# A change to a kernel

A Trainium2 kernel in raw Bass. Each change is traced through the code before it is run; then its result is given, and at the end why.

## The inputs

From the reference program:

~~~python
D_MODEL = 1024
BATCH = 1
SEQ = 512
DEPTH = 1
SB_HEADS = 16
SB_HEAD_DIM = 64
SB_WIDTH = SB_HEADS * SB_HEAD_DIM
RET_HEADS = 4
RET_QK_DIM = 256
RET_V_DIM = 2 * RET_QK_DIM
RET_QK_WIDTH = RET_HEADS * RET_QK_DIM
RET_V_WIDTH = RET_HEADS * RET_V_DIM
N_BRANCH = 2
BLOCK = 128
D_FF = -(-8 * D_MODEL // (3 * 256)) * 256
ROPE_BASE = 10000.0
EPS = 1e-6
N_MOD = 6
IN_SPLITS = (SB_WIDTH, 2 * SB_WIDTH, 3 * SB_WIDTH,
             3 * SB_WIDTH + RET_QK_WIDTH,
             3 * SB_WIDTH + 2 * RET_QK_WIDTH,
             3 * SB_WIDTH + 2 * RET_QK_WIDTH + RET_V_WIDTH,
             3 * SB_WIDTH + 2 * RET_QK_WIDTH + 2 * RET_V_WIDTH)
IN_WIDTH = 3 * SB_WIDTH + 2 * RET_QK_WIDTH + 2 * RET_V_WIDTH + N_BRANCH * D_MODEL
MEM_LEN = 256
MIX_WIDTH = D_MODEL
GDN_HEADS = 4
GDN_HEAD_DIM = 128
GDN_WIDTH = GDN_HEADS * GDN_HEAD_DIM
CFM_WIDTH = MIX_WIDTH - GDN_WIDTH
GDN_SHORT_CONV = 4
CHUNK = 64
CFM_KERNEL = 31
XATTN_HEADS = 4
D_FF_2 = 2816
FFN_CONV = 3
def setup_inputs(seed=0):
    out = dict(first_inputs(seed))
    for name, value in second_inputs(seed + 1).items():
        if name != "x":
            out[name + "_2"] = value
    return out
def setup_inputs(seed=0):
    import zlib
    import numpy as np
    out = dict(_drawn_inputs(seed))
    spreads = {}
    factors = {'g_norm1': 3.233,
     'b_branch': 8.0,
     'g_norm2': 3.221,
     'cfm_ln_b_2': 4.643,
     'ffn_conv_b_2': 3.966,
     'cfm_dw_b_2': 2.728}
    for name, (base, spread) in spreads.items():
        noise = np.random.default_rng([zlib.crc32(name.encode()), seed]).standard_normal(out[name].shape)
        drawn = base * np.exp(spread * noise) if base else spread * noise
        out[name] = jnp.asarray(drawn.astype(out[name].dtype))
    for name, factor in factors.items():
        out[name] = (out[name] * factor).astype(out[name].dtype)
    return out
~~~

## The kernel

This version passes the check below. Parts that the changes do not touch are left out, as marked.

~~~python
from contextlib import ExitStack, contextmanager
import numpy as np
import concourse.bass as bass
from concourse import mybir
F32 = mybir.dt.float32
F32R = mybir.dt.float32r
BF16 = mybir.dt.bfloat16
ALU = mybir.AluOpType
ACT = mybir.ActivationFunctionType
AX = mybir.AxisListType
P = 128
D = 1024
KT = D // P
T = 512
NB = T // P
EPS = 1e-6
UNIT = 1024
RING = 4
AHEAD = RING - 1
# ... lines 20 to 28 left out
MEM = 256
GDN_H = 4
CONV_G = 4
CONV_C = 31
# ... lines 33 to 42 stand in the diff
TRI = sum(TRI_W)
TRI_ORDER = (0, 1, 3, 2)
class At:
    def __init__(self, c, i=None, m=0):
        self.c, self.i, self.m = c, i, m
    def __add__(self, k):
        return At(self.c + k, self.i, self.m)
    def val(self):
        return self.c if self.i is None else self.i * self.m + self.c
    def slot(self, n):
        assert self.m % n == 0
        return self.c % n
    def div(self, n):
        assert self.m % n == 0
        return At(self.c // n, self.i, self.m // n)
class Count:
    def __init__(self, eng, sem):
        self.eng, self.sem, self.at = eng, sem, At(0)
    def own(self, ins):
        ins.then_inc(self.sem, 1)
        self.at = self.at + 1
        self.eng.wait_ge(self.sem, self.at.val())
    def next(self, n=1):
        self.at = self.at + n
        self.eng.wait_ge(self.sem, self.at.val())
    def skip(self, n=1):
        self.at = self.at + n
@contextmanager
def loop(eng, n, counts):
    start = [c.at.c for c, _ in counts]
    with eng.Fori(0, n) as i:
        for (c, per), s in zip(counts, start):
            c.at = At(s, i, per)
        yield i
        for (c, per), s in zip(counts, start):
            assert c.at.c == s + per, (str(c.sem), c.at.c - s, per)
    for (c, per), s in zip(counts, start):
        c.at = At(s + n * per)
# ... lines 81 to 89 left out
AB, CFM, KVQ, GATE = 0, 1, 9, 21
LEVELS = 7
# ... lines 92 to 97 left out
def starts(table):
    out, at = {}, 0
# ... lines 100 to 103 left out
U0, N_UNITS = starts(PHASES)
# ... lines 105 to 128 left out
def build_program(nc, dram):
    ctx = ExitStack()
    with ctx:
        base = nc.sbuf_base
        at = [(base + 31) // 32 * 32]
        def put(name, shape, dt=F32, where=None):
            size = int(np.prod(shape[1:])) * (2 if dt == BF16 else 4)
            size = (size + 31) // 32 * 32
            offset = at[0] if where is None else where
            if where is None:
                at[0] += size
            return nc.alloc_sbuf_tensor_at(name, list(shape), dt, offset=offset), offset + size
# ... lines 141 to 146 left out
        x_at = at[0]
# ... lines 148 to 168 left out
        sqacc = fixed("sqacc", (P, T))
        sqt = fixed("sqt", (P, T))
        tn = fixed("tn", (P, 2, T))
        over = at[0]
        def overlay(start, *specs):
# ... lines 174 to 177 left out
            assert o <= nc.sbuf_usable_end, (specs, o - nc.sbuf_usable_end)
            return out, o
        gate_t = tn
        (ada0, adac0), _ = overlay(over, ("ada0", (P, 4, UNIT), F32), ("adac0", (P, 2, UNIT), F32))
        qk_at = [norm_at, norm_at + T * 4, norm_at + 2 * T * 4, norm_at + 3 * T * 4]
        qt_hi, qt_lo, kt_hi, kt_lo = [put(n, (P, T), F32R, where=o)[0]
# ... lines 184 to 196 left out
        assert o2 <= o1
# ... lines 198 to 206 left out
        (qkvf, sgate, cfin, cfy, gb, gbt, egr, kb, kdec, bt, dect, xt3, gcols), _ = overlay(
            over, ("qkvf", (P, 12, T), F32), ("sgate", (P, GDN_H, T), F32), ("cfin", (P, CFM_T, T + CONV_C - 1), F32),
            ("cfy", (P, CFM_T, T), F32), ("gb", (P, T), F32), ("gbt", (P, NB, 36), F32), ("egr", (P, GDN_H, T), F32),
            ("kb", (P, GDN_H * T), F32), ("kdec", (P, GDN_H * T), F32), ("bt", (P, NB, T), F32), ("dect", (P, NB, T), F32),
            ("xt3", (P, T), F32), ("gcols", (P, 4, 16), F32))
        kf, vf, qf = qkvf[:, 0:4, :], qkvf[:, 4:8, :], qkvf[:, 8:12, :]
        abx, abt = kb[:, 0:T], kb[:, T:2 * T]
        xt = [sqacc[:], sqt[:], gb[:], xt3[:]]
# ... lines 215 to 220 stand in the diff
            over, ("memf", (P, KT, MEM), F32), ("mem_hi", (P, KT, MEM), F32R), ("mem_lo", (P, KT, MEM), F32R),
            ("yv", (P, KT, T), F32), ("kmt", (P, KT, MEM), F32), ("vm", (P, 2, D), F32), ("qx", (P, KT, T), F32),
# ... lines 223 to 226 left out
        ht2 = sqt
        (g_hi, g_lo), _ = overlay(over, ("g_hi", (P, FT, T), F32R), ("g_lo", (P, FT, T), F32R))
        (yv2,), _ = overlay(x_at, ("yv2", (P, KT, T), F32))
        acc = ctx.enter_context(nc.psum_tensor("acc", [P, 2 * T], F32))
        aux = ctx.enter_context(nc.psum_tensor("aux", [P, 6 * T], F32))
# ... lines 232 to 237 left out
        raw_loaded = [sem(f"raw_loaded{s}") for s in range(RING)]
        hi_ready, lo_ready, unit_used = sem("hi_ready"), sem("lo_ready"), sem("unit_used")
        acc_free = [sem("acc_free0"), sem("acc_free1")]
        S = {n: sem(n) for n in (
# ... lines 242 to 246 left out
            "hs_ready", "hrecip_ready", "tap_ready", "tap_used", "normed", "norm_hi", "x_ready",
# ... lines 248 to 251 left out
            "resid_ready", "hidden_f", "hidden_hi", "hidden",
            "mem_loaded", "nega_ready", "ab_ready", "gb_ready", "gb_turned", "gbt_ready", "gc_done", "egc_ready", "gc_seen",
# ... lines 254 to 260 stand in the diff
            "km_ready", "vm_ready", "qx_ready", "xs_done", "xmax_ready", "px_ready", "pxn_ready", "px_turned",
            "pxt_ready", "xo_hi_ready", "xo_ready", "conv0_ready", "conv2_ready", "silu2_ready",
# ... lines 263 to 267 left out
        def _(sp_):
            def load(u):
                s = u.slot(RING)
                if u.i is not None or u.c >= RING:
                    sp_.wait_ge(lo_ready, (u + (1 - RING)).val())
# ... lines 273 to 286 left out
            for u in range(RING):
# ... lines 288 to 292 left out
            load_units(RING, U0["sb_out"] + 4)
# ... lines 294 to 319 left out
        def _(pool):
            step = Count(pool, S["pool_step"])
            rsq, used = Count(pool, S["rsq_ready"]), Count(pool, S["rsq_used"])
            def add_square(k):
                rsq.next()
                if k:
                    used.own(nc.gpsimd.tensor_tensor(sqacc[:], sqacc[:], tn[:, k % 2, :], ALU.add))
# ... lines 327 to 332 left out
            def split_lo(u):
                s = u.slot(RING)
                pool.wait_ge(hi_ready, (u + 1).val())
                nc.gpsimd.tensor_tensor(w_lo[s][:], raw[s][:], w_hi[s][:].bitcast(F32),
                                        ALU.subtract).then_inc(lo_ready, 1)
            def split_units(first, end):
                with pool.Fori(0, (end - first) // RING) as i:
                    for j in range(RING):
                        split_lo(At(first + j, i, RING))
            split_units(0, U0["gdn_in"])
            def next_phase(first, end):
                for j in range(AHEAD):
                    split_lo(At(first + j))
                add_squares()
                split_lo(At(first + AHEAD))
                split_units(first + RING, end)
            tap_used = Count(pool, S["tap_used"])
            pool_taps, added = list(POOL_TAPS), [0]
            def cfm_taps(m):
                for _ in range(min(m, len(pool_taps))):
                    n, j = pool_taps.pop(0)
# ... lines 354 to 375 stand in the diff
            for k in range(KT):
                split_lo(At(U0["kv"] + AHEAD + k))
                if k:
                    add_square(k - 1)
            split_lo(At(U0["kv"] + AHEAD + KT))
            add_square(KT - 1)
            split_units(U0["kv"] + AHEAD + KT + 1, U0["up"])
            next_phase(U0["up"], NU)
        @block.scalar
        def _(act):
            step = Count(act, S["act_step"])
            own = {n: Count(act, S[n]) for n in S}
            def f(out, in_, func=ACT.Copy, **kw):
                return nc.scalar.activation(out, in_, func, **kw)
            def split_hi(u):
                if u.i is None and u.c >= NU:
                    return
                s = u.slot(RING)
                act.wait_ge(raw_loaded[s], (u.div(RING).val() + 1) * 16)
                if u.i is not None or u.c >= RING:
                    act.wait_ge(unit_used, (u + (1 - RING)).val())
                f(w_hi[s][:], raw[s][:]).then_inc(hi_ready, 1)
            def root(scale):
                own["stat_ready"].next()
                own["root_ready"].own(f(rcol[:, 0:NB], rs[:, 0:NB], ACT.Sqrt, scale=scale, bias=eps[:, 0:1]))
            def norm_hi(shift):
                for k in range(KT):
                    own["normed"].next()
                    own["norm_hi"].own(f(x_hi[:, k, :], tn[:, k % 2, :], ACT.Identity,
                                         bias=mod[:, shift * KT + k:shift * KT + k + 1]))
            def square_tile(k):
                if k >= 3:
                    own["rsq_used"].next()
                own["rsq_ready"].own(f(tn[:, k % 2, :] if k else sqacc[:], resid[:, k, :], ACT.Square))
            def scaled_tile(k, gain):
                own["res_ready"].next()
                own["norm_hi"].own(f(x_hi[:, k, :], resid[:, k, :], scale=gain[:, k:k + 1]))
# ... lines 413 to 550 left out
            with act.Fori(0, 2) as i:
                for n in range(4):
                    split_hi(At(U0["out"] + n + AHEAD, i, 4))
            root(1.0 / D)
            norm_hi(3)
            with loop(act, FT // 2, [(own["gate_ready"], 2), (own["hidden_f"], 2), (own["hidden_hi"], 2)]) as i:
                for n in range(2):
                    u, t = At(U0["ff_in"] + 2 * n, i, 4), At(2 * n)
                    split_hi(u + AHEAD)
# ... lines 560 to 562 left out
                    split_hi(u + 1 + AHEAD)
# ... lines 564 to 567 left out
            for j in range(24):
                split_hi(At(U0["ff_out"] + j + AHEAD))
# ... lines 570 to 572 left out
                if j in next_hi:
                    k = next_hi[j]
                    own["res_ready"].next()
                    own["norm_hi"].own(f(x_hi[:, k, :], resid[:, k, :], scale=gain1[:, k:k + 1]))
            f(sqt[:], resid[:, KT - 1, :], ACT.Square).then_inc(S["sq_ready"], 1)
            own["stat_ready"].next()
            step.own(f(rcol[:, 0:NB], rs[:, 1:2 * NB:2], ACT.Sqrt, scale=1.0 / D, bias=eps[:, 1:2]))
            own["root_ready"].own(f(rcol[:, NB:2 * NB], rs[:, 0:2 * NB:2], ACT.Sqrt, scale=1.0 / D, bias=eps[:, 0:1]))
# ... lines 581 to 584 left out
            def flat(x):
                return x.rearrange("p k n -> p (k n)")
            taps, made = list(POOL_TAPS), [0]
# ... lines 588 to 601 stand in the diff
            dt, logits = cols[0:GDN_H, C0["dt_bias"]:C0["dt_bias"] + 1], tn[:, 1, :]
            step.own(f(gb[32:32 + GDN_H, :], logits[32:32 + GDN_H, :], ACT.Sigmoid))
            step.own(f(abx[0:GDN_H, :], logits[0:GDN_H, :], ACT.Identity, bias=dt))
            step.own(f(abt[0:GDN_H, :], logits[0:GDN_H, :], ACT.Abs, bias=dt))
            step.own(f(abt[0:GDN_H, :], abt[0:GDN_H, :], ACT.Exp, scale=-1.0))
            own["ab_ready"].own(f(abt[0:GDN_H, :], abt[0:GDN_H, :], ACT.Ln, bias=1.0))
            def cfm_gate(n):
                split_hi(g0 + CFM + 2 * n + AHEAD)
# ... lines 610 to 615 stand in the diff
                                       aux[:, c * T:(c + 1) * T].rearrange("p (h n) -> p h n", h=GDN_H), ACT.Exp))
            def decays(c):
                own["gc_masked"].next()
                for h in range(GDN_H):
                    ins = f(dect[:, c, h * P:(h + 1) * P], aux[:, c * T + h * P:c * T + (h + 1) * P], ACT.Exp,
                            bias=ngc[:, c * 4 + h:c * 4 + h + 1])
                    (step if h < 3 else own["dec_ready"]).own(ins)
            for n in range(3):
                cfm_gate(n)
            own["gc_done"].next()
# ... lines 626 to 636 stand in the diff
            for k in range(3 * GDN_H):
                u, t, y = g0 + KVQ + k, t0 + KVQ + k, qkvf[:, k, :]
                split_hi(u + AHEAD)
                own["scaled"].next()
                last = C0["gdn_conv"] + (k + 1) * CONV_G - 1
                own["tap_made"].own(f(y, bank(t), scale=cols[:, last:last + 1]))
                cfm_taps(EARLY_POOL)
# ... lines 644 to 649 left out
            for n in range(GDN_H):
                split_hi(g0 + GATE + n + AHEAD)
                own["logits_ready"].next()
                step.own(f(sgate[:, n, :], sgate[:, n, :], ACT.Silu))
                cfm_taps(EARLY_POOL)
                if n == 0:
                    roots_of_heads()
            for c in range(NB):
# ... lines 658 to 668 stand in the diff
            for c in range(NB):
                own["vnew_done"].next()
                own["vnew_ready"].own(f(solve[:, 2 + c % 2, :], aux[:, T:2 * T]))
                if c + 1 < NB:
                    w_turned(c + 1)
                cfm_taps(1)
                own["o_done"].next()
                own["o_ready"].own(f(vf[:, :, c * P:(c + 1) * P],
                                     aux[:, 3 * T:4 * T].rearrange("p (h n) -> p h n", h=GDN_H)))
                cfm_taps(2)
            own["osq_ready"].own(f(kdec[:], flat(vf), ACT.Square))
            cfm_taps(len(taps))
            own["ostat_done"].next()
            own["groot_ready"].own(f(rcol[:, 0:16], aux[:, 4 * T:4 * T + 16], ACT.Sqrt, bias=eps[:, 0:1], scale=1.0 / P))
            own["cfc_ready"].next()
            own["cfsq_ready"].own(f(kb[:], flat(cfy[:, :, :]), ACT.Square))
            for k in range(GDN_H):
                if k == 2:
                    root(1.0 / (CFM_T * P))
                own["on_ready"].next()
                own["norm_hi"].own(f(x_hi[:, k, :], vf[:, k, :]))
            for k in range(CFM_T):
                own["cfn_ready"].next()
                step.own(f(cfy[:, k, :], cfy[:, k, :], ACT.Silu, bias=cols[:, C0["ln_b"] + k:C0["ln_b"] + k + 1]))
                own["norm_hi"].own(f(x_hi[:, GDN_H + k, :], cfy[:, k, :]))
            split_hi(At(U0["mix_out"] + AHEAD))
            act.wait_ge(S["mem_loaded"], 16)
            own["memsq_ready"].own(f(msq, flat(memf[:, :, :]), ACT.Square))
            for n in range(1, 4):
                split_hi(At(U0["mix_out"] + n + AHEAD))
            own["memstat_done"].next()
            own["memroot_ready"].own(f(rcol[:, 0:2], aux[:, 4 * T:4 * T + 2], ACT.Sqrt, scale=1.0 / D, bias=eps[:, 0:1]))
            for n in range(4, 6):
                split_hi(At(U0["mix_out"] + n + AHEAD))
            own["memn_ready"].next()
            own["mem_hi_ready"].own(f(mem_hi[:], memf[:]))
            for n in range(6, 8):
                split_hi(At(U0["mix_out"] + n + AHEAD))
# ... lines 707 to 728 left out
            XSC = (KT // XH * P) ** -0.5
            def exps(h):
                own["xmax_ready"].next()
                for t in range(NB):
                    ins = f(px[:, h % 2, t, :], aux[:, (h % 2) * 2 * T + t * MEM:(h % 2) * 2 * T + (t + 1) * MEM], ACT.Exp,
                            scale=XSC, bias=xcols[:, h % 2, 0, t:t + 1], accum_out=xcols[:, h % 2, 1, t:t + 1])
# ... lines 735 to 773 left out
        def _(dve):
# ... lines 775 to 796 left out
            ready.own(V.tensor_copy(ident_b[:], sm["ident"]))
# ... lines 798 to 920 left out
            with loop(dve, RET_H, [(own["recip_ready"], 1), (own["rs_ready"], 1), (step, 10 + 3 + 6 + 1 + 1 + 16), (own["qk_rot"], 2), (own["ada_used"], 8), (own["ada1_loaded"], 16 * KT),
# ... lines 922 to 931 left out
                for j in range(NB):
                    a, w = TRI_AT[j], TRI_W[j]
                    ins = V.tensor_tensor(rsc[:, a:a + w], aux[:, a:a + w], decay[:, 0:w], ALU.mult)
# ... lines 935 to 1003 left out
            for n in range(KT):
# ... lines 1005 to 1016 left out
                elif not last:
# ... lines 1018 to 1021 left out
                    else:
                        V.tensor_tensor(sqacc[:], sqacc[:], sqt[:], ALU.add).then_inc(S["sq_ready"], 1)
# ... lines 1024 to 1037 left out
            def flat(x):
                return x.rearrange("p k n -> p (k n)")
# ... lines 1040 to 1059 left out
            def normed_residual(y, gain, x_gain):
# ... lines 1061 to 1067 left out
                def low(k):
                    own["norm_hi"].next()
                    own["x_ready"].own(V.tensor_tensor(x_lo[:, k, :], tn[:, k % 2, :], x_hi[:, k, :].bitcast(F32),
                                                       ALU.subtract))
                for k in range(KT):
                    own["normed"].own(V.scalar_tensor_tensor(tn[:, k % 2, :], resid[:, k, :], x_gain[:, k:k + 1], rs,
# ... lines 1074 to 1081 left out
            step.own(V.memset(cfin[:, :, 0:CONV_C - 1], 0.0))
            take_rs()
            dve.wait_ge(unit_used, U0["gdn_in"] + 1)
            evict(tn[:, 1, :], t0, own["logits_ready"])
# ... lines 1086 to 1089 left out
            taps = list(DVE_TAPS)
            def cfm_taps(m):
                for _ in range(min(m, len(taps))):
                    n, j = taps.pop(0)
                    x, w, y = cfin[:, n, j:j + T], param("cfm_conv", n * CONV_C + j), cfy[:, n, :]
                    if j == 0:
# ... lines 1096 to 1108 stand in the diff
                    own["gb_ready"].own(V.tensor_scalar(gb[0:GDN_H, :], abx[0:GDN_H, :], nega[0:GDN_H, 0:1], None, ALU.mult))
                if n >= 2:
                    cfm_taps(2)
                dve.wait_ge(unit_used, U0["gdn_in"] + CFM + 2 * n + 2)
                step.own(V.tensor_tensor(bank(t + 1), bank(t + 1), rs_sb, ALU.mult))
                own["gate_ready"].next()
                own["cfin_ready"].own(V.tensor_tensor(cfin[:, n, CONV_C - 1:], bank(t + 1), gate_t[:, n % 2, :], ALU.mult))
# ... lines 1116 to 1123 stand in the diff
            step.own(V.tensor_tensor(bg.rearrange("p (c h) -> p c h", c=NB), gbt[:, :, 32:36],
                                     egc.rearrange("p (c h) -> p c h", c=NB), ALU.mult))
            cfm_taps(1)
            cfm_tile(3)
            cfm_taps(2)
# ... lines 1129 to 1131 left out
            def beta_k(c):
                b = c % 2
                own["beta_row"].next()
                own["kb_ready"].own(V.tensor_tensor(kb[:].rearrange("p (h n) -> p h n", h=GDN_H)[:, :, c * P:(c + 1) * P],
                                                    kf[:, :, c * P:(c + 1) * P], heads(aux[:, b * T:(b + 1) * T]), ALU.mult))
            def lower(c):
                b = 2 + c
# ... lines 1139 to 1144 stand in the diff
                b = 2 + c
                own["kv_turned"].next()
                own["kv_token"].own(V.tensor_tensor(vf[:, :, c * P:(c + 1) * P], heads(aux[:, b * T:(b + 1) * T]),
                                                    spread(gbt[:, c, 32:36]), ALU.mult))
            def token_k(c):
                b, cc = 2 + c % 2, slice(c * T, (c + 1) * T)
                own["kv_turned"].next()
                k = heads(aux[:, b * T:(b + 1) * T])
                step.own(V.tensor_tensor(heads(kb[:, cc]), k, spread(bg[:, c * 4:c * 4 + 4]), ALU.mult))
                own["kv_token"].own(V.tensor_tensor(heads(kdec[:, cc]), k,
                                                    heads(dect[:, c, :])[:, :, P - 1:P].broadcast_to([P, GDN_H, P]),
                                                    ALU.mult))
            def conv_tile(k):
                t, y = t0 + KVQ + k, qkvf[:, k, :]
                dve.wait_ge(unit_used, U0["gdn_in"] + KVQ + k + 1)
                own["scaled"].own(V.tensor_tensor(bank(t), bank(t), rs_sb, ALU.mult))
                cfm_taps(1)
                own["tap_made"].next()
                for d in range(1, CONV_G):
                    w = param("gdn_conv", k * CONV_G + CONV_G - 1 - d)
                    ins = V.scalar_tensor_tensor(y[:, d:], bank(t)[:, 0:T - d], w, y[:, d:], ALU.mult, ALU.add)
                    (step if d < CONV_G - 1 else own["conv_ready"]).own(ins)
                free(t)
            for k in range(GDN_H):
                conv_tile(k)
                cfm_taps(1)
# ... lines 1171 to 1174 left out
            own["k_normed"].own(V.tensor_tensor(flat(kf), flat(kf), aux[:, 0:4 * T], ALU.mult))
# ... lines 1176 to 1179 left out
            beta_k(2)
            beta_k(3)
# ... lines 1182 to 1193 stand in the diff
            def gate_tile(n):
                dve.wait_ge(unit_used, U0["gdn_in"] + GATE + n + 1 if n < GDN_H - 1 else U0["gdn_in"] + 28)
                evict(sgate[:, n, :], t0 + GATE + n, own["logits_ready"])
            def norm_q(n):
# ... lines 1198 to 1215 stand in the diff
                own["zs_ready"].own(V.tensor_tensor(heads(solve[:, n % 2, :]), heads(aux[:, (n % 2) * T:(n % 2 + 1) * T]),
                                                    repeat(halves[:, 1 + n // NB, :]), ALU.mult))
            n_solve = (LEVELS - 1) * NB
            keep_halves(0)
# ... lines 1220 to 1236 stand in the diff
            within(0)
            for c in range(NB):
                if c + 1 < NB:
# ... lines 1240 to 1243 left out
                    else:
                        if c >= 2:
                            dve.wait_ge(S["o_done"], c)
                        step.own(V.tensor_tensor(heads(after), heads(state[(c + 1) % 2]), spread(egl[:, c * 4:c * 4 + 4]),
# ... lines 1248 to 1251 left out
                cfm_taps(5)
            cfm_taps(len(taps))
# ... lines 1254 to 1256 left out
            for k in range(CFM_T):
                ins = V.scalar_tensor_tensor(cfy[:, k, :], aux[:, 5 * T:6 * T], -1.0 / (CFM_T * P), cfy[:, k, :],
                                             ALU.mult, ALU.add)
                (step if k < CFM_T - 1 else own["cfc_ready"]).own(ins)
            def low(k, src):
                own["norm_hi"].next()
                own["x_ready"].own(V.tensor_tensor(x_lo[:, k, :], src, x_hi[:, k, :].bitcast(F32), ALU.subtract))
# ... lines 1264 to 1290 left out
            for n in range(KT):
                dve.wait_ge(unit_used, U0["mix_out"] + n + 1)
                sublayer_tile(At(T0["mix_out"] + n), yv[:, n, :])
# ... lines 1294 to 1296 left out
                elif n == 4:
                    own["hs_ready"].next()
                    for k in range(KT):
                        ins = V.scalar_tensor_tensor(memf[:, k, :], memf[:, k, :], param("mem_g", k),
# ... lines 1301 to 1347 left out
            with loop(dve, FT // 2, [(step, 4), (own["conv0_ready"], 4), (own["conv2_ready"], 4),
                                     (own["silu2_ready"], 2), (own["hidden_f"], 2), (own["hidden_hi"], 2),
                                     (own["hidden"], 2)]) as i:
                for n in range(2):
                    for m in range(2):
                        t = At(T0["up"] + 2 * n + m, i, 4)
                        own["conv0_ready"].next()
                        for d in range(1, CONV_F):
                            at_ = i * (4 * CONV_F) + (C0["ff_conv"] + (2 * n + m) * CONV_F + CONV_F - 1 - d)
                            w, y = cols[:, bass.ds(at_, 1)], tn[:, m, d:]
                            ins = V.scalar_tensor_tensor(y, bank(t)[:, 0:T - d], w, y, ALU.mult, ALU.add)
# ... lines 1359 to 1380 left out
        def _(pe):
            own = {n: Count(pe, S[n]) for n in S}
            M = nc.tensor.matmul
            ones = small[:, SM0["ones"]:SM0["ones"] + P]
            ident = small[:, SM0["ident"]:SM0["ident"] + P]
# ... lines 1386 to 1414 left out
            def tile(u, t, hi, lo, width=T, extra=0):
# ... lines 1416 to 1421 left out
                m.then_inc(unit_used, 1 + extra)
# ... lines 1423 to 1445 left out
            def stat(sources=None):
                if sources is None:
                    own["sq_ready"].next()
                column_sums(5 * T, sources or [sqacc]).then_inc(S["stat_ready"], 1)
# ... lines 1450 to 1455 left out
            def modulation(src, m=0):
                for n in range(KT):
                    at_ = 4 * T + m * KT + n
                    ins = M(aux[:, at_:at_ + 1], src[:, n * P:(n + 1) * P], ones[:, 0:1], start=True, stop=True)
                ins.then_inc(S["ada_ready"], 1)
# ... lines 1461 to 1630 left out
            def gdn_tile(n, extra=0):
                tile(g0 + n, t0 + n, x_hi, x_lo, extra=extra)
# ... lines 1633 to 1649 left out
            m.then_inc(S["gb_turned"], 1)
# ... lines 1651 to 1663 left out
            M(aux[:, 5 * T:5 * T + 16], tri, gbt[:, :, 0:GDN_H], start=True, stop=True).then_inc(S["gc_done"], 1)
# ... lines 1665 to 1682 left out
            def beta_row(c):
                for h in range(GDN_H):
                    at_ = (c % 2) * T + h * P
                    m = M(aux[:, at_:at_ + P], gbt[:, c, 32 + h:33 + h].broadcast_to([P, P]), ident, start=True, stop=True)
                m.then_inc(S["beta_row"], 1)
            def products(c):
                own["kb_ready"].next()
                for h in range(GDN_H):
                    at_ = slice(h * T + c * P, h * T + (c + 1) * P)
                    m = M(aux[:, (2 + c) * T + h * P:(2 + c) * T + (h + 1) * P], kf[:, h, c * P:(c + 1) * P], kb[:, at_],
                          start=True, stop=True)
                m.then_inc(S["kk_done"], 1)
            def to_tokens(src, c, bk):
                for h in range(GDN_H):
                    m = nc.tensor.transpose(aux[:, bk * T + h * P:bk * T + (h + 1) * P], src[:, h, c * P:(c + 1) * P], ident)
                m.then_inc(S["kv_turned"], 1)
            def turn(c):
                for h in range(GDN_H):
                    m = nc.tensor.transpose(aux[:, c * T + h * P:c * T + (h + 1) * P], xt[c][:, h * P:(h + 1) * P], ident)
                m.then_inc(S["x_turned"], 1)
            own["gsq_ready"].next(GDN_H)
            head_sums(5 * T, kdec).then_inc(S["gstat_done"], 1)
            gdn_tile(14)
# ... lines 1706 to 1708 left out
            gdn_tile(15)
# ... lines 1710 to 1712 left out
            gdn_tile(16)
# ... lines 1714 to 1717 left out
            gdn_tile(17)
            products(2)
            products(3)
            gdn_tile(18)
            own["xt_ready"].next(2)
            pe.wait_ge(S["kvq_ready"], 2 * GDN_H)
# ... lines 1724 to 1754 stand in the diff
                    hh = slice(h * P, (h + 1) * P)
# ... lines 1756 to 1783 stand in the diff
                    own["at_ready"].next()
                for h in range(GDN_H):
                    m = M(aux[:, 2 * T + h * P:2 * T + (h + 1) * P], kf[:, h, c * P:(c + 1) * P],
                          qf[:, h, c * P:(c + 1) * P], start=True, stop=True)
                m.then_inc(S["qk_done"], 1)
            def w_turned(c):
                each(0, kb[:, c * T:(c + 1) * T], xt[c]).then_inc(S["wt_done"], 1)
            within(0)
            for c in range(NB):
                vn, before = solve[:, 2 + c % 2, :], state[(c + 1) % 2]
                for h in range(GDN_H):
                    hh = slice(h * P, (h + 1) * P)
                    m = M(aux[:, T + h * P:T + (h + 1) * P], xt[c][:, hh], vf[:, h, c * P:(c + 1) * P],
                          start=h == 0, stop=c == 0, skip_group_check=True)
                if c:
                    own["nwt_ready"].next()
                    own["s_ready"].next()
                    for h in range(GDN_H):
                        hh = slice(h * P, (h + 1) * P)
                        m = M(aux[:, T + h * P:T + (h + 1) * P], solve[:, c % 2, hh], before[:, hh], start=False, stop=True,
                              skip_group_check=True)
                m.then_inc(S["vnew_done"], 1)
                if c + 1 < NB:
                    w_turned(c + 1)
                own["vnew_ready"].next()
                if c + 1 < NB:
                    each(4, kdec[:, c * T:(c + 1) * T], vn).then_inc(S["s_done"], 1)
                pe.wait_ge(S["at_ready"], c + 1)
                if c:
                    pe.wait_ge(S["o_ready"], c)
                for h in range(GDN_H):
                    hh, out = slice(h * P, (h + 1) * P), aux[:, 3 * T + h * P:3 * T + (h + 1) * P]
                    m = M(out, vn[:, hh], att[c % 2][:, hh], start=True, stop=c == 0)
                    if c:
                        m = M(out, before[:, hh], egr[:, h, c * P:(c + 1) * P], start=False, stop=True)
                m.then_inc(S["o_done"], 1)
                if c + 1 < NB:
# ... lines 1821 to 1827 stand in the diff
            m.then_inc(S["cfsum_done"], 1)
            own["hrecip_ready"].next()
            head_spread(range(GDN_H), 0)
            own["cfsq_ready"].next()
            stat([kb[:, k * T:(k + 1) * T] for k in range(CFM_T)])
            spread_rs()
            u, t = At(U0["mix_out"]), At(T0["mix_out"])
# ... lines 1835 to 1977 left out
    assert [(n, len(stream[n])) for n, _ in PHASES] == PHASES
    assert [(n, params[n].shape[1]) for n, _ in COLS] == COLS
# ... lines 1980 to 2000 left out
~~~

## The check

Each version is built for the chip and then run in the instruction-level simulator with its race detector on. The run must end, and the outputs must be finite and agree with the reference within bounds. A version can fail by a data race, a semaphore race, a deadlock, NaN or inf, wrong values, a read of memory that it has not written, or a refusal by the build. The simulator fills memory that was never written with NaN and refuses most reads of bytes that still belong to an earlier tile.

## Change 1, to the kernel above

~~~diff
--- before.py
+++ after.py
@@ -33,10 +33,11 @@
 CONV_F = 3
 XH = 4
 CFM_T = 4
-CFM_SHARED = 15
-DVE_TAPS = [(n, j) for n in (0, 1) for j in range(CFM_SHARED if n else CONV_C)]
-POOL_TAPS = [(n, j) for n in (3, 2, 1) for j in range(CFM_SHARED if n == 1 else 0, CONV_C)]
+CFM_SHARED = 9
+DVE_TAPS = [(0, j) for j in range(7)] + [(3, j) for j in range(CFM_SHARED)] + [(0, j) for j in range(7, CONV_C)]
+POOL_TAPS = [(n, j) for n in (1, 2, 3) for j in range(CFM_SHARED if n == 3 else 0, CONV_C)]
 EARLY_POOL = 2
+TN_TAPS, LATE_TAPS = 8, 42
 X_MIX = 32
 TRI_AT = (0, 512, 1024, 896)
 TRI_W = tuple(T - P * j for j in range(NB))
@@ -215,6 +216,14 @@
         ngc, egc, bg, egl = [gcols[:, n, :] for n in range(4)]
         (xm, att2, state2, solve), _ = overlay(x_at, ("xm", (P, NB, T), F32), ("att2", (P, 2, T), F32),
                                                ("state2", (P, 2, T), F32), ("solve", (P, 4, T), F32))
+        late = put("late", (P, 4, T), F32, where=x_at + 24 * 1024)[0]
+        def product_at(m):
+            return m % 2 if m < TN_TAPS else 2 + m % 2 if m < LATE_TAPS else 2 + (m - LATE_TAPS) % 6
+        def product(m):
+            return [sqacc[:], sqt[:], tn[:, 0, :], tn[:, 1, :], late[:, 0, :], late[:, 1, :], late[:, 2, :],
+                    late[:, 3, :]][product_at(m)]
+        def product_used(m):
+            return max([n + 1 for n in range(m) if product_at(n) == product_at(m)], default=0)
         att = [att2[:, 0, :], att2[:, 1, :]]
         state = [state2[:, 0, :], state2[:, 1, :]]
         (memf, mem_hi, mem_lo, yv, kmt, vm, qx, px, pxt, xcols), _ = overlay(
@@ -254,7 +263,7 @@
             "logits_ready", "scaled", "tap_made", "conv_ready", "kvq_ready", "gsq_ready", "gstat_done", "groot_ready", "k_normed", "q_normed",
             "cfin_ready", "gc_row", "egr_ready", "gc_masked", "dec_ready", "beta_row", "kb_ready",
             "kk_done", "xt_ready", "x_turned", "x_first", "kv_turned", "kv_token", "zz_done", "zs_ready",
-            "xz_done", "x_upd", "qk_done", "at_ready", "wt_done", "nwt_ready", "vnew_done", "vnew_ready", "o_done",
+            "xz_done", "x_upd", "x_new", "qk_done", "at_ready", "wt_done", "nwt_ready", "vnew_done", "vnew_ready", "o_done",
             "o_ready", "s_done", "s_ready", "qe_ready", "cf_pool", "cf_dve", "cfsum_done", "cfc_ready", "cfsq_ready",
             "cfn_ready", "osq_ready", "ostat_done", "on_ready", "gdn_over",
             "memsq_ready", "memstat_done", "memroot_ready", "memn_ready", "mem_hi_ready", "mem_ready",
@@ -354,22 +363,19 @@
                     added[0] += 1
                     if j == 0:
                         continue
-                    if (n, j) == (1, CFM_SHARED):
+                    if (n, j) == (3, CFM_SHARED):
                         pool.wait_ge(S["cf_dve"], 1)
                     pool.wait_ge(S["tap_ready"], added[0])
-                    tap_used.own(nc.gpsimd.tensor_tensor(cfy[:, n, :], cfy[:, n, :], tn[:, tap_used.at.c % 2, :],
+                    tap_used.own(nc.gpsimd.tensor_tensor(cfy[:, n, :], cfy[:, n, :], product(tap_used.at.c),
                                                          ALU.add))
             for j in range(28):
                 split_lo(At(U0["gdn_in"] + j))
-                if j >= KVQ + AHEAD:
+                if j >= CFM + 4 + AHEAD:
                     cfm_taps(EARLY_POOL)
-            cfm_taps(4)
-            for j in range(AHEAD):
-                split_lo(At(U0["mix_out"] + j))
-                cfm_taps(4)
             cfm_taps(len(pool_taps))
             pool.sem_inc(S["cf_pool"], 1)
-            split_lo(At(U0["mix_out"] + AHEAD))
+            for j in range(RING):
+                split_lo(At(U0["mix_out"] + j))
             split_units(U0["mix_out"] + RING, U0["kv"])
             for j in range(AHEAD):
                 split_lo(At(U0["kv"] + j))
@@ -588,14 +594,16 @@
             def cfm_taps(m):
                 for _ in range(min(m, len(taps))):
                     n, j = taps.pop(0)
+                    if j == 0 or (n, j) == (3, CFM_SHARED):
+                        act.wait_ge(S["cfin_ready"], n + 1)
                     x, w = cfin[:, n, j:j + T], cols[:, C0["cfm_conv"] + n * CONV_C + j:C0["cfm_conv"] + n * CONV_C + j + 1]
                     if j == 0:
                         own["tap_ready"].own(f(cfy[:, n, :], x, ACT.Identity, scale=w,
                                                bias=cols[:, C0["cfm_b"] + n:C0["cfm_b"] + n + 1]))
                         continue
-                    if made[0] >= 2:
-                        act.wait_ge(S["tap_used"], made[0] - 1)
-                    own["tap_ready"].own(f(tn[:, made[0] % 2, :], x, scale=w))
+                    if product_used(made[0]):
+                        act.wait_ge(S["tap_used"], product_used(made[0]))
+                    own["tap_ready"].own(f(product(made[0]), x, scale=w))
                     made[0] += 1
             split_hi(g0 + AHEAD)
             own["logits_ready"].next()
@@ -610,6 +618,8 @@
                 own["logits_ready"].next()
                 own["gate_ready"].own(f(gate_t[:, n % 2, :], gate_t[:, n % 2, :], ACT.Sigmoid))
                 split_hi(g0 + CFM + 2 * n + 1 + AHEAD)
+                if n >= 2:
+                    cfm_taps(2)
             def row_exps(c):
                 own["gc_row"].next()
                 own["egr_ready"].own(f(egr[:, :, c * P:(c + 1) * P],
@@ -626,11 +636,12 @@
             own["egc_ready"].own(f(egc[:], aux[:, 5 * T:5 * T + 16], ACT.Exp))
             for c in range(NB):
                 row_exps(c)
+            cfm_taps(2)
             own["gc_seen"].next()
             for c in range(NB):
                 decays(c)
             cfm_gate(3)
-            act.wait_ge(S["cfin_ready"], CFM_T)
+            cfm_taps(2)
             def roots_of_heads():
                 own["gstat_done"].next()
                 own["groot_ready"].own(f(rcol[:, 0:16], aux[:, 5 * T:5 * T + 16], ACT.Sqrt, bias=eps[:, 0:1]))
@@ -658,11 +669,15 @@
                 own["x_turned"].next()
                 act.wait_ge(unit_used, U0["gdn_in"] + 28)
                 own["x_first"].own(f(xm[:, c, :], aux[:, c * T:(c + 1) * T]))
+            assert made[0] <= LATE_TAPS
             for j in range(25, 28):
                 split_hi(g0 + j + AHEAD)
                 cfm_taps(1)
             for n in range((LEVELS - 1) * NB):
-                cfm_taps(2)
+                cfm_taps(1 + n % 2)
+                if n < (LEVELS - 2) * NB:
+                    own["x_turned"].next()
+                    own["x_new"].own(f(xt[n % NB], aux[:, (4 + n % 2) * T:(5 + n % 2) * T]))
             def w_turned(c):
                 own["wt_done"].next()
                 own["nwt_ready"].own(f(solve[:, c % 2, :], aux[:, 0:T], scale=-1.0))
@@ -1096,13 +1111,17 @@
                         step.own(V.tensor_scalar(y, x, w, param("cfm_b", n), ALU.mult, ALU.add))
                     else:
                         ins = V.scalar_tensor_tensor(y, x, w, y, ALU.mult, ALU.add)
-                        (step if taps else own["cf_dve"]).own(ins)
+                        (own["cf_dve"] if not taps or (n, j) == (3, CFM_SHARED - 1) else step).own(ins)
             def cfm_tile(n):
                 t = t0 + CFM + 2 * n
                 dve.wait_ge(unit_used, U0["gdn_in"] + CFM + 2 * n + 1)
                 evict(gate_t[:, n % 2, :], t, own["logits_ready"])
                 for k in range(2 * n, 2 * n + 2):
                     final_norm(k)
+                if n == 1:
+                    own["gb_turned"].next()
+                    own["gbt_ready"].own(V.tensor_copy(
+                        gbt[:], aux[:, 5 * T:6 * T].rearrange("p (c n) -> p c n", c=NB)[:, :, 0:36]))
                 if n == 0:
                     own["ab_ready"].next()
                     step.own(V.scalar_tensor_tensor(abx[0:GDN_H, :], abx[0:GDN_H, :], 0.0, abt[0:GDN_H, :], ALU.max, ALU.add))
@@ -1116,8 +1135,6 @@
                 free(t + 1)
             cfm_tile(0)
             cfm_tile(1)
-            own["gb_turned"].next()
-            own["gbt_ready"].own(V.tensor_copy(gbt[:], aux[:, 5 * T:6 * T].rearrange("p (c n) -> p c n", c=NB)[:, :, 0:36]))
             cfm_tile(2)
             own["egc_ready"].next()
             own["gc_seen"].own(V.tensor_scalar(ngc[:], aux[:, 5 * T:5 * T + 16], -1.0, None, ALU.mult))
@@ -1139,6 +1156,8 @@
                 own["kk_done"].next()
                 own["dec_ready"].next()
                 step.own(V.tensor_tensor(bt[:, c, :], aux[:, b * T:(b + 1) * T], dect[:, c, :], ALU.mult))
+                if c == 0:
+                    dve.wait_ge(S["tap_used"], TN_TAPS)
                 step.own(V.tensor_tensor(heads(xt[c]), heads(bt[:, c, :]), repeat(halves[:, 0, :]), ALU.mult))
                 own["xt_ready"].own(V.tensor_tensor(heads(xt[c]), repeat(sm["ident"]), heads(xt[c]), ALU.add))
             def beta_v(c):
@@ -1182,12 +1201,14 @@
             lower(0)
             conv_tile(8)
             lower(1)
+            cfm_taps(1)
             conv_tile(9)
             lower(2)
             beta_v(0)
             beta_v(1)
             conv_tile(10)
             lower(3)
+            cfm_taps(1)
             conv_tile(11)
             beta_v(2)
             beta_v(3)
@@ -1198,18 +1219,20 @@
                 own["hs_ready"].next()
                 q = flat(qf[:, 2 * n:2 * n + 2, :])
                 own["q_normed"].own(V.scalar_tensor_tensor(q, q, P ** -0.5, aux[:, 4 * T:6 * T], ALU.mult, ALU.mult))
+            def query_decay(h):
+                (step if h < GDN_H - 1 else own["qe_ready"]).own(V.tensor_tensor(egr[:, h, :], egr[:, h, :], qf[:, h, :],
+                                                                                ALU.mult))
             gate_tile(0)
-            cfm_taps(1)
             inverse_of_roots()
-            cfm_taps(1)
+            token_k(0)
+            token_k(1)
             gate_tile(1)
             norm_q(0)
-            token_k(0)
-            token_k(1)
+            token_k(2)
+            token_k(3)
             gate_tile(2)
             norm_q(1)
-            token_k(2)
-            token_k(3)
+            step.own(V.tensor_copy(egl.rearrange("p (c h) -> p h c", c=NB), egr[:, :, P - 1:T:P]))
             gate_tile(3)
             def keep_halves(n):
                 own["zz_done"].next()
@@ -1220,17 +1243,16 @@
             for n in range(n_solve):
                 if n + 1 < n_solve:
                     keep_halves(n + 1)
-                if n == 4:
-                    own["egr_ready"].next(NB)
-                    step.own(V.tensor_copy(egl.rearrange("p (c h) -> p h c", c=NB),
-                                           egr[:, :, P - 1:T:P]))
-                    own["qe_ready"].own(V.tensor_tensor(flat(egr[:, :, :]), flat(egr[:, :, :]), flat(qf), ALU.mult))
-                cfm_taps(1)
+                if n in (3, 7, 11, 15):
+                    query_decay(n // 4)
+                elif n % 2 == 0:
+                    cfm_taps(1)
                 own["xz_done"].next()
                 c, b = n % NB, n % 2
                 if n < n_solve - NB:
-                    step.own(V.tensor_tensor(xm[:, c, :], xm[:, c, :], aux[:, (2 + b) * T:(3 + b) * T], ALU.subtract))
-                own["x_upd"].own(V.tensor_tensor(xt[c], xt[c], aux[:, (4 + b) * T:(5 + b) * T], ALU.subtract))
+                    own["x_upd"].own(V.tensor_tensor(xm[:, c, :], xm[:, c, :], aux[:, (2 + b) * T:(3 + b) * T], ALU.subtract))
+                else:
+                    own["x_upd"].own(V.tensor_tensor(xt[c], xt[c], aux[:, (4 + b) * T:(5 + b) * T], ALU.subtract))
             def within(c):
                 own["qk_done"].next()
                 own["at_ready"].own(V.tensor_tensor(att[c % 2], aux[:, 2 * T:3 * T], dect[:, c, :], ALU.mult))
@@ -1724,31 +1746,31 @@
             to_tokens(vf, 0, 2)
             to_tokens(vf, 1, 3)
             gdn_tile(19)
+            gdn_tile(20)
             own["xt_ready"].next(2)
             to_tokens(vf, 2, 4)
             to_tokens(vf, 3, 5)
-            gdn_tile(20)
             turn(0)
             turn(1)
             gdn_tile(21)
             own["kv_token"].next(4)
             own["gsq_ready"].next(GDN_H)
             head_sums(5 * T, kdec).then_inc(S["gstat_done"], 1)
+            to_tokens(kf, 0, 2)
+            to_tokens(kf, 1, 3)
             gdn_tile(22)
             own["hrecip_ready"].next()
             head_spread((0, 1), 4)
-            to_tokens(kf, 0, 2)
-            to_tokens(kf, 1, 3)
+            own["kv_token"].next(2)
+            to_tokens(kf, 2, 2)
+            to_tokens(kf, 3, 3)
             gdn_tile(23)
             own["q_normed"].next()
             head_spread((2, 3), 4)
             own["kv_token"].next(2)
-            to_tokens(kf, 2, 2)
-            to_tokens(kf, 3, 3)
-            gdn_tile(24, extra=3)
-            own["kv_token"].next(2)
             turn(2)
             turn(3)
+            gdn_tile(24, extra=3)
             own["q_normed"].next()
             def each(bk, lhs, rhs):
                 for h in range(GDN_H):
@@ -1756,28 +1778,39 @@
                     m = M(aux[:, bk * T + h * P:bk * T + (h + 1) * P], lhs[:, hh], rhs[:, hh], start=True, stop=True)
                 return m
             n_solve = (LEVELS - 1) * NB
+            early = n_solve - NB
             def update(n):
                 c, b = n % NB, n % 2
                 own["zs_ready"].next()
+                if n < early:
+                    each(2 + b, xt[c], solve[:, b, :]).then_inc(S["xz_done"], 1)
+                else:
+                    each(4 + b, solve[:, b, :], xt[c]).then_inc(S["xz_done"], 1)
+            def turn_back(n):
+                c, b = n % NB, 4 + n % 2
+                pe.wait_ge(S["x_upd"], n + 1)
                 if n >= 2:
-                    own["x_upd"].next()
-                if n < n_solve - NB:
-                    each(2 + b, xt[c], solve[:, b, :])
-                each(4 + b, solve[:, b, :], xt[c]).then_inc(S["xz_done"], 1)
+                    own["x_new"].next()
+                for h in range(GDN_H):
+                    m = nc.tensor.transpose(aux[:, b * T + h * P:b * T + (h + 1) * P], xm[:, c, h * P:(h + 1) * P], ident)
+                m.then_inc(S["x_turned"], 1)
             for n in range(n_solve):
                 if n < 2:
                     own["x_first"].next()
-                elif n < NB:
-                    pass
-                else:
-                    pe.wait_ge(S["x_upd"], n - NB + 1)
-                each(n % 2, bt[:, n % NB, :], xm[:, n % NB, :]).then_inc(S["zz_done"], 1)
+                elif n >= NB:
+                    pe.wait_ge(S["x_upd"], n - NB + 1 if n <= early + 2 else n - 2)
                 if n == 1:
                     own["x_first"].next(2)
+                each(n % 2, bt[:, n % NB, :], xm[:, n % NB, :]).then_inc(S["zz_done"], 1)
+                if n >= 2 and n - 2 < early:
+                    turn_back(n - 2)
                 if n:
+                    if n - 1 >= NB:
+                        pe.wait_ge(S["x_new"], n - NB if n - 1 < early else min(n - 2, early))
                     update(n - 1)
+            pe.wait_ge(S["x_upd"], n_solve - 2)
             update(n_solve - 1)
-            own["x_upd"].next(2)
+            pe.wait_ge(S["x_upd"], n_solve)
             own["qe_ready"].next()
             def within(c):
                 if c:
@@ -1821,7 +1854,7 @@
                     within(c + 1)
             own["osq_ready"].next()
             head_sums(4 * T, kdec).then_inc(S["ostat_done"], 1)
-            own["cf_dve"].next()
+            own["cf_dve"].next(2)
             own["cf_pool"].next()
             for k in range(CFM_T):
                 m = M(rs, ones, cfy[:, k, :], start=k == 0, stop=k == CFM_T - 1)
~~~

### Trace

1. Hunks in order.
- Constants: DVE taps become (0,0..6), (3,0..8), (0,7..30), 40 in all. Pool taps become tile 1, tile 2, then (3,9..30), 84 in all.
- `late` sits at x_at+24 KiB. Product slots are sqacc, sqt, tn0, tn1 and late0..3. Semaphore `x_new` is added.
- Pool: taps start at j=8, and the mix_out splits follow all taps.
- ACT: taps start in `cfm_gate(2)`, the `cfin_ready` 4 wait goes, and xt copies join the solve.
- DVE: `cf_dve` gets two increments, the gbt copy moves into `cfm_tile(1)`, a wait on `tap_used` 8 is added, `token_k` and `egl` move, and qe is split by head.
- PE: tile 20, the kf turns and turn(2)/turn(3) move, and the solve transposes xm instead of computing a second product. `cf_dve.next(2)`.

2. Slots. For m<8 the products alternate sqacc/sqt. For 8..41 they alternate tn0/tn1. From 42 they rotate over six. `product_used(2)`=1, (8)=0, (42)=41, (44)=0, (48)=43. Each is the previous user of the slot plus one, and Pool's `tap_used.own` counts products in the same order.

3. Does sqacc or sqt clash with xt[0] or xt[1]? `lower(0)` waits for `tap_used` 8, so m=0..7 are consumed first. ACT makes taps 2+2+2+2 by the `cfm_taps(2)` right after `cfm_gate(3)`: one is (1,0), so m=0..6. Product m=7 comes at KVQ k=0, long before conv_tile(7), after which `lower(0)` runs. There is neither a cycle nor an overlap. `rs_sb` is not in these buffers, since conv tiles read it after lower(1) has written xt[1]. The body of `final_norm` is left out.

4. Does m=8 or m=9 overwrite gate_t while DVE reads it, now that the `cfin_ready` 4 wait is gone? Both are made at k=0 after `own["scaled"].next()`. DVE increments scaled in conv_tile(0), after `cfin_ready` of tile 3 was waited on. Ordered. The reads of cfin are covered by `act.wait_ge(S["cfin_ready"], n + 1)` at (1,0), (2,0) and (3,9).

5. Pool against ACT. Pool j=8 takes taps 1,2, made after ACT's split_hi(9), which needs unit_used 6. Unit 5 is already split. Pool j=9 takes taps 3,4, made after row_exps. PE can have needed only hi units up to 9 there, and lo 9 is issued. At j=10, ACT's split_hi(11) needs tile 7. At j=12+k, the taps follow scaled(9+k). At j=27 the totals agree: 20 groups of 2, and ACT's 8+24+8=40. No cycle. The delayed mix_out splits are needed only after cf_pool, and ACT's taps never need them.

6. late. xm 8 KiB, att2 4, state2 4 and solve 8 give 24 KiB, so late is 24..32 KiB. If x_hi and x_lo fill 32 KiB (their lines are left out), it lies in x_lo tiles 4..7. At the assert, 40 taps mean 38 products, at most 42. Slot 4 starts at m=44, after ACT waited for unit_used gdn_in+28, so x_lo is dead. Later x_lo[4..7] writes come after cfn, behind cf_pool. Closed.

7. DVE taps. Before tile 3's cfin write there are 2+1+2=5 taps, and 2 more follow, so exactly the seven (0,j) are gone before (3,0), with cfin tile 3 already written. `cf_dve` is incremented at (3,8) and at the last tap, matching `next(2)`. Pool waits for 1 before (3,9), so cfy[3] has ordered writers.

8. gbt move. DVE now waits for gb_turned before freeing tile 4's accumulator bank. Could PE turn gb only after a tile that needs that bank? The PE lines around it are partly left out, so no cycle is shown. gb_ready comes from cfm_tile(0), which is earlier.

9. The egr_ready wait is gone. DVE reads egr after `lower` waited on `dec_ready`, which ACT increments after all row_exps, each self-waited. egl is copied before `query_decay(0)`. Both norm_q calls precede the decays. qe_ready comes once, at n=15, and PE takes one.

10. Token order. PE: vf0..3 into banks 2..5, wait 4, gstat into 5, kf0/kf1 into 2/3, tile 22, spread into 4/5, wait 2, kf2/kf3, tile 23, q_normed, spread, wait 2, turns into 2/3, tile 24. DVE: gate 0, roots, token 0,1, gate 1, norm_q 0, token 2,3, gate 2, norm_q 1, gate 3. Each wait meets an earlier issue: tile 22 needs conv 11's bank, tile 23 gate 0's, tile 24 gate 1's. kv_token totals 8. Does token_k overwrite kdec while head_sums reads it? token_k(0) now follows `inverse_of_roots`, behind groot and gstat_done. xt_ready 4 needs lower(3), which needs only tile 19. Tile 20 needs conv 9's free. Good.

11. Solve algebra. `each(2 + b, xt[c], solve)` is X·Z, and xm loses it. The transpose of the new xm goes to aux 4+b and ACT copies it to xt. For n≥20, xt loses ZᵀXᵀ directly. It equals the old recurrence.

12. First trips. x_first counts 1, then 2, then 4 before zz(1), so banks 0..3 are copied before reuse. n=2: zz(2), turn_back(0) after x_upd 1 into bank 4, whose q_normed wait has passed, then update(1). n=4: x_upd≥1, zz(4), turn_back(2) after x_new 1, update(3).

13. Middle trip n=10: x_upd≥7, zz(10), turn_back(8) waits for x_upd 9 and x_new 7, and update(9) waits for x_new 6, the copy of step 5, same c. Update(9) writes bank 3, whose step 7 was read at x_upd 8.

14. Last trips. n=21: turn_back(19), x_new≥19, update(20) into bank 4, last copied as step 18. n=22: x_new≥20, update(21) into bank 5. n=23: x_upd≥21, update(22) reuses bank 4 after step 20 is read. Then x_upd 22, update(23), x_upd 24. ACT loops n<20 and PE makes 20 turns, so x_turned matches. DVE's keep_halves(n+1) needs zz(n+1), which waits at most for x_upd n through earlier work. No cycle.

15. Operand rules. Transposes read fp32 SBUF and write PSUM. ACT reads PSUM and writes SBUF. Each VectorE subtraction takes one PSUM input, as the Trainium skill's PSUM page requires. Pool reads only SBUF.

16. Weighing: no printed line yields a fault. The riskiest access is update(20) overwriting bank 4 after ACT's copy, closed by `min(n - 2, early)`=19. The residue is the unseen PE position of gb_turned and `final_norm`. The forecast is a pass.

Verdict before the run: it passes the check (chance of passing: 85 in 100).

### Result

The version passed the check. It also gave the right result on a Trainium2 chip.

## Why change 1 passed

A near version deadlocked:

~~~text
DeadlockException: Deadlock detected!
simulate(): machine quiescent with 15 timeline(s) still parked — deadlock:
  Core 0: PL waits for DVE, DVE waits for PE, PE waits for ACT, ACT waits for PL.
  The program has branches, so an instruction said to be still to come may never run.
  Core 0: PL is stuck at I-909 (EventSemaphore, just before kernel.py:369): cf_dve (Sem222) is 0 and must be >= 1. DVE I-5088 (TensorScalarPtr, kernel.py:1113) would add 1, but comes 20 instructions after I-5056, where DVE is stuck.
[cut]
~~~

From that version to this one:

~~~diff
--- before.py
+++ after.py
@@ -35,5 +35,5 @@
 CFM_T = 4
 CFM_SHARED = 9
-DVE_TAPS = [(n, j) for n in (0, 3) for j in range(CFM_SHARED if n else CONV_C)]
+DVE_TAPS = [(0, j) for j in range(7)] + [(3, j) for j in range(CFM_SHARED)] + [(0, j) for j in range(7, CONV_C)]
 POOL_TAPS = [(n, j) for n in (1, 2, 3) for j in range(CFM_SHARED if n == 3 else 0, CONV_C)]
 EARLY_POOL = 2
@@ -1112,5 +1112,5 @@
                     else:
                         ins = V.scalar_tensor_tensor(y, x, w, y, ALU.mult, ALU.add)
-                        (step if taps else own["cf_dve"]).own(ins)
+                        (own["cf_dve"] if not taps or (n, j) == (3, CFM_SHARED - 1) else step).own(ins)
             def cfm_tile(n):
                 t = t0 + CFM + 2 * n
@@ -1855,5 +1855,5 @@
             own["osq_ready"].next()
             head_sums(4 * T, kdec).then_inc(S["ostat_done"], 1)
-            own["cf_dve"].next()
+            own["cf_dve"].next(2)
             own["cf_pool"].next()
             for k in range(CFM_T):
~~~

The weakest place is the handover of `cfy[3]`. Pool waits for `cf_dve` 1 before (3,9), its 63rd tap. ACT makes that product at solve trip n=13, as m=60. Products from m=42 on rotate over six slots, so m=66 at n=17 waits for `tap_used` 61, an increment Pool makes only after passing that wait. ACT's `x_new` copy comes after the taps of the same trip, and PE and then DVE depend on it.

The passing order puts (3,8) 16th of DVE's 40 taps. DVE's calls reach it in `conv_tile(4)`, well before the solve, and `(n, j) == (3, CFM_SHARED - 1)` increments `cf_dve` there.

The near version made (3,8) the last tap and incremented only when `taps` was empty. DVE's calls make 37 taps by the end of the solve, so that increment lay beyond it. Its message shows the same circle: PL on `cf_dve` 0, DVE on PE, PE on ACT, ACT on PL, with the DVE increment 20 instructions ahead. That ACT stands on the product ring and PE on `x_new` is likely; the message does not print those waits.

The rule comes from the code: each engine waits in program order, so the increment must precede every DVE wait that depends on Pool having passed its `cf_dve` wait.

The trace in hindsight. The forecast was right. Step 7 came nearest: it placed `cf_dve` at (3,8) and found ordered writers, but never asked whether DVE gets there before ACT's ring fills. Steps 5 and 14 say no cycle without following that path, so the deciding risk stayed untested. Steps 12 to 14 do close the new bank and `xt` reuse.

Step 4 is false in "Both are made at k=0": that trip makes taps 9 and 10, which are m=7 and m=8; m=9 comes at k=1. Its ordering still holds.

Step 6 assumed the left-out layout of `x_hi` and `x_lo`; steps 3 and 8 left `final_norm` and PE's wait for the gb turn open. The pass settles these for the simulator; the separate chip run gave right results.

To carry over. When work on a shared buffer is split between engines and another engine starts doing critical copies between its products, check that the handover increment comes, in its engine's order, before any wait that depends on those copies, counting how many products the ring absorbs.
